# A change to a kernel

A Trainium2 kernel in raw Bass. Each change is traced through the code before it is run; then its result is given, and at the end why.

## The inputs

From the reference program:

~~~python
D_MODEL = 1024
BATCH = 1
SEQ = 512
DEPTH = 1
GRID_W = 64
CTX_LEN = 256
RET_HEADS = 4
RET_DK = 128
RET_DV = 128
RET_CHUNK = 128
GLA_HEADS = 4
GLA_DK = 64
GLA_DV = 128
GLA_RANK = 16
GLA_TAU = 16.0
GLA_CHUNK = 64
RET_WIDTH = RET_HEADS * RET_DV
GLA_WIDTH = GLA_HEADS * GLA_DV
D_MIX = RET_WIDTH + GLA_WIDTH
D_FF = 2816
N_MOD = 9
ROPE_BASE = 10000.0
EPS = 1e-6
IN_WIDTHS = (RET_HEADS * RET_DK, RET_HEADS * RET_DK, RET_WIDTH, RET_WIDTH,
             GLA_HEADS * GLA_DK, GLA_HEADS * GLA_DK, GLA_WIDTH, GLA_WIDTH, GLA_RANK, GLA_RANK)
IN_COLS = sum(IN_WIDTHS)
IN_SPLITS = tuple(int(v) for v in np.cumsum(IN_WIDTHS)[:-1])
N_ATTN_HEADS = 8
HEAD_DIM = 64
ATTN_WIDTH = N_ATTN_HEADS * HEAD_DIM
N_RG_BLOCKS = 8
RG_WIDTH = 512
RG_BLOCK = RG_WIDTH // N_RG_BLOCKS
MIX_WIDTH = ATTN_WIDTH + RG_WIDTH
IN_COLS_2 = 3 * ATTN_WIDTH + 2 * RG_WIDTH
DILATED_PATTERNS = ((128, 1), (512, 4), (2048, 16))
BAND_BLOCK = 64
ROPE_THETA = 10000.0
CONV_WIDTH = 4
RG_C = 8.0
def setup_inputs(seed=0):
    out = dict(first_inputs(seed))
    for name, value in second_inputs(seed + 1).items():
        if name != "x":
            out[name + "_2"] = value
    return out
def setup_inputs(seed=0):
    import zlib
    import numpy as np
    out = dict(_drawn_inputs(seed))
    spreads = {}
    factors = {'norm1_w': 5.843,
     'ret_norm_w': 6.61,
     'gla_norm_w': 6.976,
     'norm3_w': 6.271,
     'rg_a_b_2': 8.0,
     'rg_x_b_2': 8.0,
     'norm_cross_g_2': 8.0,
     'norm_mem_g_2': 6.988,
     'norm_mlp_g_2': 5.491}
    for name, (base, spread) in spreads.items():
        noise = np.random.default_rng([zlib.crc32(name.encode()), seed]).standard_normal(out[name].shape)
        drawn = base * np.exp(spread * noise) if base else spread * noise
        out[name] = jnp.asarray(drawn.astype(out[name].dtype))
    for name, factor in factors.items():
        out[name] = (out[name] * factor).astype(out[name].dtype)
    return out
~~~

## The kernel

This version passes the check below. Parts that the changes do not touch are left out, as marked.

~~~python
import math
from contextlib import ExitStack
import numpy as np
import concourse.bass as bass
from concourse import mybir
P = 128
D = 1024
KC = D // P
LAT, CTX = 512, 256
TOK = LAT + CTX
HALF = TOK // 2
DFF = 2816
FF = DFF // P
FF_GROUPS = (8, 8, 6)
assert sum(FF_GROUPS) == FF
DFF2 = 4096
NMOD = 9
EPS = 1e-6
RING = 4
PANEL = KC * P
# ... lines 21 to 27 stand in the diff
P_FFN1 = 0
P_WIN = P_FFN1 + N_FFN
P_WOUT = P_WIN + 28
P_FFN2 = P_WOUT + 8
P_WIN2 = P_FFN2 + N_FFN
P_WOUT2 = P_WIN2 + 28
# ... lines 34 to 36 left out
N_PANELS = P_MLP + 2 * DFF2 // P
assert all(p % RING == 0 for p in (P_WIN, P_WOUT, P_FFN2, P_WIN2, P_WOUT2, P_CQ, P_CO, P_MLP, N_PANELS))
VEC_WIDTHS = dict(norm1_w=8, norm2_w=8, norm3_w=8, final_norm_w=8, norm_mix_g_2=8, norm_cross_g_2=8, norm_mem_g_2=8,
                  norm_mlp_g_2=8, norm_final_g_2=8, ada_b=72, ret_norm_w=4, gla_norm_w=4, gla_gate_b_f=2,
# ... lines 41 to 60 left out
SCORE_BANKS = (0, 1, 6, 7)
# ... lines 62 to 65 left out
LT = LAT // P
HEADS = 4
# ... lines 68 to 75 left out
def build(nc, x_t, ctx_t, cond, ada_t, vecs, panels, lr_w, gate_w, decays, rope_grid, u_tab, level_masks, diag2, ident_h,
          ada_p, cond_t, mem_t, positions, rope_pp_h, window_bias, rg_w, out):
# ... lines 78 to 80 left out
    with ExitStack() as stack:
        KB = 1024
        origin = -(-nc.sbuf_base // 64) * 64
        def at(name, cols, offset, dt=f32, rows=P):
            return nc.alloc_sbuf_tensor_at(name, [rows, cols], dt, offset=origin + offset)
        R_RAW, R_HI, R_LO, R_XL, R_XC, R_H, R_G = 0, 16 * KB, 32 * KB, 48 * KB, 64 * KB, 72 * KB, 120 * KB
        R_TMP, R_ADA, R_VEC = 168 * KB, 180 * KB, 202 * KB
        raw = at("raw", RING * PANEL, R_RAW)
        whi = at("whi", RING * PANEL, R_HI, f32r)
        wlo = at("wlo", RING * PANEL, R_LO, f32r)
        x_lat = at("x_lat", KC * LAT, R_XL)
        x_ctx = at("x_ctx", KC * CTX, R_XC)
        h_hi = at("h_hi", KC * TOK, R_H, f32r)
        h_lo = at("h_lo", KC * TOK, R_H + 24 * KB, f32r)
        g_hi = at("g_hi", KC * TOK, R_G, f32r)
        g_lo = at("g_lo", KC * TOK, R_G + 24 * KB, f32r)
        rdiag = at("rdiag", TOK, R_G)
# ... lines 98 to 107 stand in the diff
        scales = at("scales", 5 * KC, R_VEC + 1408)
        gates = at("gates", 4 * KC, R_VEC + 1664)
        eps_zero = at("eps_zero", 2, R_VEC + 1792)
        eps_t, zero_t = eps_zero[:, 0:1], eps_zero[:, 1:2]
        head_rms = at("head_rms", 2 * LT, R_VEC + 2336)
# ... lines 113 to 116 left out
        ident = at("ident", P, R_VEC + 5440)
        rq = at("rq", HEADS * LAT, R_G)
        rk = at("rk", HEADS * TOK, R_G + 8 * KB)
        rg = at("rg", HEADS * LAT, R_G + 20 * KB)
        gg = at("gg", HEADS * LAT, R_G + 28 * KB)
        gf = at("gf", 2 * TOK, R_G + 36 * KB)
        gb = at("gb", 2 * TOK, R_G + 42 * KB)
# ... lines 124 to 128 left out
        gk = at("gk", 2 * TOK, R_TMP)
        rope_tmp = at("rope_tmp", LAT, R_TMP + 6 * KB)
        rope_cs = at("rope_cs", 2 * LAT, R_TMP + 8 * KB)
# ... lines 132 to 136 left out
        o_hi = at("o_hi", KC * LAT, R_H, f32r)
        o_lo = at("o_lo", KC * LAT, R_H + 16 * KB, f32r)
        decay_f = at("decay_f", UW + 640, R_H + 16 * KB)
        decay_b = at("decay_b", UW + 640, R_H + 40 * KB)
        s_ring = [at(f"s_ring{b}", LAT, R_H + (22 + 24 * b) * KB) for b in range(2)]
        u_sb = at("u_sb", UW, R_TMP + 8 * KB)
        o_sb = at("o_sb", LAT, R_TMP + 6 * KB)
        o_sq = at("o_sq", LAT, R_ADA + 20 * KB)
        o_pair = [o_sb, at("o_pair1", LAT, R_TMP + 10 * KB)]
        f_pair = [o_sq, at("f_pair1", LAT, R_ADA + 16 * KB)]
        s_gla = at("s_gla", 2 * TILES * LAT, R_G)
        ctx_k = [at(f"ctx_k{hp}", 2 * CTX, R_G + (12 + 12 * hp) * KB) for hp in range(2)]
        q_lv = at("q_lv", 2 * LAT, R_ADA)
        k_lv = at("k_lv", 2 * LAT, R_ADA + 4 * KB)
        d_lv = at("d_lv", 4 * LAT, R_H + 32 * KB)
        cum = at("cum", 4 * LAT, R_H + 40 * KB)
        suf = at("suf", LAT, R_TMP + 8 * KB)
        masks = at("masks", 7 * P, R_XC, i32)
        diag2_sb = at("diag2_sb", P, R_XC + 3584)
        lsig = at("lsig", 16, R_VEC + 1568)
        nlsig = at("nlsig", 4, R_VEC + 1632)
        ls_tmp = at("ls_tmp", 4 * 16, R_TMP + 11 * KB)
        aq = at("aq", 4 * LAT, R_G)
        ak = at("ak", 4 * LAT, R_G + 8 * KB)
        av = at("av", LT * 512, R_G + 16 * KB)
        ru = at("ru", 4 * LAT, R_G + 24 * KB)
        ry = at("ry", 4 * LAT, R_G + 32 * KB)
        ck = at("ck", HEADS * CTX, R_G + 40 * KB)
        cv = at("cv", 2 * 512, R_G + 44 * KB)
        pos_i = at("pos_i", LAT, R_TMP, i32)
        angle = at("angle", LAT, R_TMP + 2 * KB)
        turns = at("turns", LAT, R_TMP + 4 * KB)
        cs2 = at("cs2", 2 * LAT, R_TMP + 8 * KB)
# ... lines 170 to 174 left out
        prob_t = [at("prob_t0", 2 * LT * LAT, R_H + 32 * KB), at("prob_t1", 2 * LT * LAT, R_G + 24 * KB)]
# ... lines 176 to 181 left out
        rg_h = at("rg_h", 2 * LAT, R_TMP)
        ps = stack.enter_context(nc.psum_tensor("ps", [P, 8 * 512], f32))
        def bank(b, n=512, c0=0):
            return ps[:, b * 512 + c0:b * 512 + c0 + n]
        sems = {}
        def sem(name):
            sems[name] = stack.enter_context(nc.semaphore(name))
            return sems[name]
        raw_ready = [sem(f"raw_ready{s}") for s in range(RING)]
        hi_done, lo_done, panel_done = sem("hi_done"), sem("lo_done"), sem("panel_done")
        ada_ready = [sem(f"ada_ready{s}") for s in range(ADA_RING)]
# ... lines 193 to 199 stand in the diff
        silu_done, up_evac, ghi_done, g_ready, down_evac = (sem(n) for n in ("silu_done", "up_evac", "ghi_done", "g_ready", "down_evac"))
        sq_ready, sum_done, stats_ready, root_ready, diag_ready, rstd_ready, xn_ready, hhi_done, h_ready = (
            sem(n) for n in ("sq_ready", "sum_done", "stats_ready", "root_ready", "diag_ready", "rstd_ready", "xn_ready", "hhi_done",
                             "h_ready"))
        out_done = sem("out_done")
        small_loaded = sem("small_loaded")
        mem_loaded, pos_loaded, win2_evac, cs_arg, cs_ready, rope2_done, bias_loaded, rg_loaded, cq_evac = (
            sem(n) for n in ("mem_loaded", "pos_loaded", "win2_evac", "cs_arg", "cs_ready", "rope2_done", "bias_loaded", "rg_loaded", "cq_evac"))
        a_scores, a_max, a_exp, a_prob, a_trans, a_copied, a_values = (
            sem(n) for n in ("a_scores", "a_max", "a_exp", "a_prob", "a_trans", "a_copied", "a_values"))
        rg_conv, rg_gates, rg_sig, rg_la, rg_exp, rg_v, rg_root, rg_hid = (
            sem(n) for n in ("rg_conv", "rg_gates", "rg_sig", "rg_la", "rg_exp", "rg_v", "rg_root", "rg_hid"))
        ls_exp, lsig_ready = sem("ls_exp"), sem("lsig_ready")
        lr_lo_done = sem("lr_lo_done")
        lr_split, lr_pe, lr_act, gate_act, gate_dve = (sem(n) for n in ("lr_split", "lr_pe", "lr_act", "gate_act", "gate_dve"))
        win_evac, rope_loaded, rope_done, u_loaded, masks_loaded = (
            sem(n) for n in ("win_evac", "rope_loaded", "rope_done", "u_loaded", "masks_loaded"))
        arg_ready, exp_ready, s_ready, s_evac, pv_done = (sem(n) for n in ("arg_ready", "exp_ready", "s_ready", "s_evac", "pv_done"))
        o_ready, o_copied, mean_ready, o_centred, osq_ready, var_ready, oroot_ready, o_scaled, ohi_done, mix_ready = (
            sem(n) for n in ("o_ready", "o_copied", "mean_ready", "o_centred", "osq_ready", "var_ready", "oroot_ready",
                             "o_scaled", "ohi_done", "mix_ready"))
        means_ready = sem("means_ready")
        cum_ready, hdiag_ready, spread_ready = sem("cum_ready"), sem("hdiag_ready"), sem("spread_ready")
        d_ready, x_ready, qk_ready, unit_ready, unit_dve, unit_act, ctx_arg, ctx_exp = (
            sem(n) for n in ("d_ready", "x_ready", "qk_ready", "unit_ready", "unit_dve", "unit_act", "ctx_arg", "ctx_exp"))
        block = stack.enter_context(nc.Block())
# ... lines 226 to 235 left out
        def vcol(name, j=0, n=1):
            return vec[:, VEC_AT[name] + j:VEC_AT[name] + j + n]
        def mod(row, part):
            c = (row * NMOD + part) * KC
            return mods[:, c:c + KC]
# ... lines 241 to 249 left out
        def md(row, part):
            return lambda kc: mods[:, (row * NMOD + part) * KC + kc:(row * NMOD + part) * KC + kc + 1]
        def vc(name):
            return lambda kc: vcol(name, kc)
        norms = [Norm(0, TOK, (sc(0), sc(1)), (md(0, 0), md(1, 0))),
# ... lines 255 to 261 left out
        H_BEFORE = [sum(8 for m in norms[:n] if not m.last) for n in range(9)]
# ... lines 263 to 276 left out
        def ada_before(n):
            return ADA_FIRST + sum(ADA_PER_PAIR[m] * FF_GROUPS[m] // 2 for m in range(n))
        def ada_rows(n, k):
            k0 = ada_before(n)
            return sum(r * (ada_before(m + 1) - ada_before(m)) for m, r in enumerate(ADA_ROWS[:n])) + 2 * ADA_FIRST + ADA_ROWS[n] * (k - k0)
# ... lines 282 to 285 left out
        SELF = attention_items(8, aq, ak, av, DH, LAT, 0, 0, 12)
# ... lines 287 to 308 left out
        def unit_bank(u, a):
            return 4 * ((u + 1) % 2) + 2 * a
        def scores_of(a):
            return s_gla[:, a * TILES * LAT:(a + 1) * TILES * LAT].rearrange("p (j i) -> p j i", j=TILES)
        @block.sync
# ... lines 314 to 320 stand in the diff
            sp.dma_start(ident[:, :], ident_h).then_inc(small_loaded, 16)
# ... lines 322 to 332 stand in the diff
                    sp.dma_start(raw[:, s * PANEL:(s + 1) * PANEL],
                                 panels[ds(i * RING + s, 1)].rearrange("a p n -> (a p) n")).then_inc(raw_ready[s], 16)
            for kc in range(KC):
                sp.wait_ge(xn_ready, 7 * KC + kc + 1)
                sp.dma_start(out[0, :, kc * LAT:(kc + 1) * LAT], x_lat[:, kc * LAT:(kc + 1) * LAT]).then_inc(out_done, 16)
            sp.wait_ge(out_done, 16 * KC)
        @block.gpsimd
        def _(pool):
            def gla_distances():
                for hp in range(2):
                    pool.wait_ge(cum_ready, hp + 1)
                    for u in range(1, TOP + 1):
# ... lines 345 to 348 left out
                        for d in range(2):
                            c = (d if h < P else 2 + d) * LAT
                            src = cum[:, c:c + LAT].rearrange("p (n h) -> p n h", h=2 * h)
                            ref = src[:, :, h - 1 + d:h + d].broadcast_to([P, LAT // (2 * h), 2 * h])
                            o = (2 * (u % 2) + d) * LAT
                            ins = pool.tensor_tensor(d_lv[:, o:o + LAT].rearrange("p (n h) -> p n h", h=2 * h), src, ref, ALU.subtract)
                        ins.then_inc(d_ready, 1)
# ... lines 356 to 361 stand in the diff
                pool.tensor_tensor(wlo[:, sl], raw[:, sl], whi[:, sl].bitcast(f32), ALU.subtract).then_inc(lo_done, 1)
            with pool.Fori(0, P_WOUT // RING) as i:
                for s in range(RING):
                    low_part(s, i * RING + s)
            low_part(0, P_WOUT)
# ... lines 367 to 374 left out
        def _(act):
            chain = [0]
            def link(ins):
                chain[0] += 1
                ins.then_inc(act_chain, 1)
                act.wait_ge(act_chain, chain[0])
            def round_panel(s, turn, p_done=None):
                act.wait_ge(raw_ready[s], turn * 16)
                if p_done is not None:
                    act.wait_ge(panel_done, done(p_done))
                sl = slice(s * PANEL, (s + 1) * PANEL)
                act.activation(whi[:, sl], raw[:, sl], ACT.Copy).then_inc(hi_done, 1)
# ... lines 387 to 400 left out
            def square_both(kc):
# ... lines 402 to 409 left out
                act.activation(scaled[:, 0:LAT], x, ACT.Square, scale=vcol("final_norm_w", kc))
                act.activation(scaled[:, LAT:TOK], mem, ACT.Square).then_inc(sq_ready, 1)
            def norm(m):
                if m.n == 4:
                    act.wait_ge(means_ready, 1)
                    act.activation(rms[:, :], rms[:, :], ACT.Sqrt).then_inc(root_ready, 2)
                else:
# ... lines 417 to 422 stand in the diff
                    return
                for kc in range(KC):
                    act.wait_ge(xn_ready, m.xn0 + kc + 1)
                    b = (kc % 2) * TOK
                    for j, (_, n, c0, _) in enumerate(m.segs()):
                        o = h_hi[:, h_at(kc, c0):h_at(kc, c0) + n]
                        if m.B is None:
                            ins = act.activation(o, prod[:, b + c0:b + c0 + n], ACT.Copy)
# ... lines 431 to 433 left out
            def hidden_up(G):
# ... lines 435 to 437 left out
                with act.Fori(0, G["g"] // f_per) as i:
                    for u in range(f_per):
                        if G["layer"] == 0 and (u == 0 or ADA_PER_PAIR[G["n"]] == 6):
                            for j in range(ADA_RING):
                                k = ada_before(G["n"]) + i * ADA_PER_PAIR[G["n"]] + u * ADA_RING + j
                                act.wait_ge(ada_used, ada_rows(G["n"], k - ADA_RING + 1))
                                act.dma_start(ada_w[:, j * D:(j + 1) * D],
                                              ada_t[ds(k, 1)].rearrange("a p n -> (a p) n")).then_inc(ada_ready[j], 16)
# ... lines 446 to 452 left out
                        src, dst = bank(b0, T), act_a[:, b:b + T]
                        act.activation(dst, src, ACT.Silu if G["gated"] else ACT.Relu).then_inc(silu_done, 1)
                        act.wait_ge(up_evac, f + 3)
                        fo = (i * f_per + u) * TOK
                        act.activation(g_hi[:, ds(fo, T)], prod[:, b:b + T], ACT.Copy).then_inc(ghi_done, 1)
            def hidden_down(G):
                if G["last"]:
                    outputs_and_squares(G["p_down"], norms[(1, 3, 7)[G["layer"]]])
# ... lines 461 to 475 left out
            def head_out(j):
# ... lines 477 to 479 left out
                act.activation(o_sb[:, :], bank(2), ACT.Copy).then_inc(o_copied, 1)
# ... lines 481 to 483 left out
            def head_root(j):
                act.wait_ge(var_ready, j + 1)
                act.activation(o_sq[:, :], bank(4), ACT.Sqrt, bias=eps_t, scale=float(D // P)).then_inc(oroot_ready, 1)
            def head_hi(j):
# ... lines 488 to 490 left out
                src = rg[:, j * LAT:(j + 1) * LAT]
                act.activation(o_hi[:, j * LAT:(j + 1) * LAT], src, ACT.Copy).then_inc(ohi_done, 1)
            def gate_step(n):
                if n == 0:
                    act.wait_ge(lr_pe, 1)
                    for b, c0, nn in token_cols(TOK):
                        ins = act.activation(lr_t[:, c0:c0 + nn], ps[0:LR_COLS, (5 + 2 * b) * 512:(5 + 2 * b) * 512 + nn], ACT.Copy)
                    ins.then_inc(lr_act, 1)
                elif 2 <= n < 6:
# ... lines 500 to 503 left out
                    for b in range(2):
                        ins = act.activation(gate_y[:, b * HALF:(b + 1) * HALF], bank(1 + 4 * hp + 2 * b, HALF), ACT.Identity,
                                             bias=vcol(("gla_gate_b_f", "gla_gate_b_b")[d], hp))
# ... lines 507 to 513 left out
            def projected(n, b):
# ... lines 515 to 518 left out
                if kind == "rq":
                    act.activation(rq[:, j * LAT:(j + 1) * LAT], bank(b), ACT.Copy, scale=P ** -0.5).then_inc(win_evac, 1)
                elif kind in ("rk", "gk"):
                    j = first - 20 if kind == "gk" else j
                    dst = (rk if kind == "rk" else gk)[:, j * TOK:(j + 1) * TOK]
                    act.activation(dst, bank(b, TOK), ACT.Copy).then_inc(win_evac, 1)
                elif kind == "gq":
                    j = first - 22
                    act.activation(gq[:, j * LAT:(j + 1) * LAT], bank(b), ACT.Copy, scale=64 ** -0.5).then_inc(win_evac, 1)
                elif kind in ("rg", "gg"):
                    dst = (rg if kind == "rg" else gg)[:, j * LAT:(j + 1) * LAT]
                    act.activation(dst, bank(b), ACT.Silu).then_inc(win_evac, 1)
                else:
# ... lines 532 to 534 left out
                    for t in range(TILES):
                        dst = lat[:, t * 512:(t + 1) * 512] if t < LT else ctx[:, (t - LT) * 512:(t - LT + 1) * 512]
                        ins = act.activation(dst, bank(V_BANKS[kind][t]), ACT.Copy)
                    ins.then_inc(win_evac, 1)
            def input_projection():
# ... lines 540 to 542 left out
                act.activation(lr_hi[:, :], lr_raw[:, :], ACT.Copy).then_inc(lr_split, 1)
# ... lines 544 to 598 left out
            def unit_copy(hp, u):
                for m in ((-1,) if u == 2 else (TOP - 1,) if u == TOP else ()) + ((TOP,) if u == TOP else ()):
# ... lines 601 to 605 left out
                    for a in range(2):
# ... lines 607 to 613 left out
                        else:
                            for t in range(LT):
                                o = (t ^ 1) * P
                                ins = act.activation(S[:, t, o:o + P], bank(b, P, t * P), ACT.Copy)
                    ins.then_inc(unit_act, 1)
            def pair_out(hp):
                for a in range(2):
# ... lines 621 to 625 left out
                    act.activation(o_pair[a][:, :], bank(5 + 2 * a), ACT.Copy).then_inc(o_copied, 1)
                    act.activation(f_pair[a][:, :], bank(5 + 2 * a), ACT.Square).then_inc(osq_ready, 1)
            def pair_root(hp):
                act.wait_ge(var_ready, HEADS + hp + 1)
                act.activation(head_rms[:, :], bank(5, 2 * LT), ACT.Sqrt, bias=eps_t, scale=float(D // P)).then_inc(oroot_ready, 1)
            def pair_hi(hp):
                for a in range(2):
                    j = HEADS + 2 * hp + a
                    act.wait_ge(o_scaled, j + 1)
                    act.activation(o_hi[:, j * LAT:(j + 1) * LAT], o_pair[a][:, :], ACT.Copy).then_inc(ohi_done, 1)
            def input_projection2():
                act.wait_ge(h_ready, H_BEFORE[5])
                act.dma_start(pos_i[:, :], positions.partition_broadcast(P)).then_inc(pos_loaded, 16)
                act.dma_start(rg_sb[:, :], rg_w).then_inc(rg_loaded, 16)
                for n, (kind, first, n_p) in enumerate(WIN2):
# ... lines 641 to 644 left out
                    if kind in ("q", "k", "u"):
                        dst = {"q": aq, "k": ak, "u": ru}[kind]
                        act.activation(dst[:, j * LAT:(j + 1) * LAT], bank(b), ACT.Copy).then_inc(win2_evac, 1)
                    elif kind == "y":
                        act.activation(ry[:, j * LAT:(j + 1) * LAT], bank(b), ACT.Gelu_apprx_tanh).then_inc(win2_evac, 1)
                    elif kind == "ck":
                        act.activation(ck[:, j * CTX:(j + 1) * CTX], bank(b, CTX), ACT.Copy).then_inc(win2_evac, 1)
                    else:
                        dst = av if kind == "v" else cv
                        for t, vb in enumerate(V_BANKS[kind]):
                            ins = act.activation(dst[:, t * 512:(t + 1) * 512], bank(vb), ACT.Copy)
# ... lines 656 to 665 left out
            def rg_step(c, step):
                if step == 0:
# ... lines 668 to 670 left out
                    for z in range(2):
                        sl = slice(z * LAT, (z + 1) * LAT)
                        act.activation(rg_r[:, sl], bank(1 + 4 * z), ACT.Sigmoid, bias=vcol("rg_a_b_2", 4 * z + c))
                        ins = act.activation(rg_i[:, sl], bank(3 + 4 * z), ACT.Sigmoid, bias=vcol("rg_x_b_2", 4 * z + c))
# ... lines 675 to 682 left out
            def rg_split():
                act.wait_ge(panel_done, done(P_WOUT2 - 1))
                for c in range(4):
                    act.activation(o_hi[:, (4 + c) * LAT:(5 + c) * LAT], ru[:, c * LAT:(c + 1) * LAT], ACT.Copy).then_inc(ohi_done, 1)
            def exponential(A, n):
# ... lines 688 to 693 left out
                src = row if A is SELF else bank(SCORE_BANKS[n % 4], A["keys"])
                act.activation(row, src, ACT.Exp, bias=stat[:, sl:sl + 1], scale=float(A["dk"]) ** -0.5,
                               accum_out=stat[:, P_BUFS + sl:P_BUFS + sl + 1]).then_inc(a_exp, 1)
            def transposed(A, m):
# ... lines 698 to 701 left out
                act.activation(dst[:, 0:kt, it * P:(it + 1) * P], bank(2 + m % 2, kt * P).rearrange("p (j i) -> p j i", j=kt),
                               ACT.Copy).then_inc(a_copied, 1)
            def merged(A, c):
                act.wait_ge(a_values, 2 * c + 2 if A is SELF else A["h0"] + c + 1)
                act.activation(o_hi[:, c * LAT:(c + 1) * LAT], bank(4 + c % 2), ACT.Copy).then_inc(ohi_done, 1)
# ... lines 707 to 731 left out
            def cross_queries():
                for j in range(4):
                    q = P_CQ + j + 2
                    round_panel(q % RING, q // RING + 1, q - RING)
                    act.wait_ge(panel_done, done(P_CQ + j))
                    act.activation(aq[:, j * LAT:(j + 1) * LAT], bank(2 * j), ACT.Copy).then_inc(cq_evac, 1)
            act.wait_ge(vec_loaded, 16)
            act.wait_ge(small_loaded, 80)
            link(act.activation(lsig[:, 8:16], vcol("rg_lambda_2", 0, 8), ACT.Copy))
# ... lines 741 to 753 stand in the diff
            norm(norms[1])
            input_projection()
            retention()
            gla()
            outputs_and_squares(P_WOUT, norms[2])
            norm(norms[2])
# ... lines 760 to 764 left out
            norm(norms[4])
# ... lines 766 to 768 left out
            outputs_and_squares(P_WOUT2, norms[5])
            norm(norms[5])
            cross_queries()
            cross_attention()
            for c, q in enumerate(range(P_CO + 2, P_CO + 6)):
                round_panel(q % RING, q // RING + 1, q - RING)
                if c:
                    square(norms[6], 2 * c - 2)
                    square(norms[6], 2 * c - 1)
            square(norms[6], KC - 2)
            square(norms[6], KC - 1)
            norm(norms[6])
# ... lines 781 to 783 left out
            norm(norms[7])
        @block.vector
        def _(dve):
            chain = [0]
            def link(ins):
                chain[0] += 1
                ins.then_inc(dve_chain, 1)
                dve.wait_ge(dve_chain, chain[0])
            def ada_products(k, w, rows, rows_done):
                for r in range(rows):
                    dve.wait_ge(ada_used, rows_done + r)
                    dve.scalar_tensor_tensor(out=ada_prod[:, :], in0=w, scalar=1.0, in1=cond_b[:, r * D:(r + 1) * D], op0=ALU.mult,
                                             op1=ALU.mult, accum_out=mods[:, ds(r * NMOD * KC + k, 1)]).then_inc(ada_used, 1)
            def ada_chunk(k, s, turn, rows, rows_done):
                dve.wait_ge(ada_ready[s], turn * 16)
                ada_products(k, ada_w[:, s * D:(s + 1) * D], rows, rows_done)
            def add_bias(parts, rows):
                n = (parts[1] - parts[0]) * KC
                for r in range(rows):
                    c = (r * NMOD + parts[0]) * KC
                    link(dve.tensor_tensor(mods[:, c:c + n], mods[:, c:c + n], vcol("ada_b", parts[0] * KC, n), ALU.add))
            def norm_scale(j, row, part, w):
                link(dve.scalar_tensor_tensor(scales[:, j * KC:(j + 1) * KC], mod(row, part), 1.0, vcol(w, 0, KC), ALU.add, ALU.mult))
# ... lines 807 to 817 left out
            def diagonal_of(dst, c0, n):
                eye = ident[:, :].rearrange("p (o i) -> p o i", o=1).broadcast_to([P, n, P])
                r = rms[:, c0:c0 + n].rearrange("p (t o) -> p t o", o=1).broadcast_to([P, n, P])
                return dve.scalar_tensor_tensor(dst[:, 0:n * P].rearrange("p (t i) -> p t i", i=P), eye, float(D), r, ALU.mult, ALU.mult)
            def token_factors(m):
                if m.n == 4:
                    link(dve.tensor_tensor(scales[:, 0:KC], vcol("final_norm_w", 0, KC), vcol("norm_mix_g_2", 0, KC), ALU.mult))
                    dve.wait_ge(stats_ready, 5)
                    link(dve.tensor_scalar(rms[:, 0:LT], bank(4, LT), EPS, None, ALU.add))
                    dve.scalar_tensor_tensor(rms[:, LT:2 * LT], rms[:, 0:LT], EPS, bank(4, LT, LT), ALU.mult, ALU.add)
                    dve.tensor_scalar(rms[:, 2 * LT:LT + TILES], bank(4, 2, 2 * LT), EPS, None, ALU.add).then_inc(means_ready, 1)
                    dve.wait_ge(root_ready, 5)
                    link(dve.reciprocal(rms[:, :], rms[:, :]))
                    diagonal_of(rdiag, LT, TILES).then_inc(diag_ready, 1)
                    diagonal_of(rdiag_x, 0, LT).then_inc(diag_ready, 1)
                    return
                n = m.T // P
                dve.wait_ge(root_ready, m.n + 1)
                link(dve.reciprocal(rms[:, 0:n], rms[:, 0:n]))
                diagonal_of(rdiag, 0, n).then_inc(diag_ready, 1)
            def norm(m):
                if m.n:
                    token_factors(m)
                dve.wait_ge(rstd_ready, 4 if m.n == 4 else m.n + 1)
                for kc in range(KC + 1):
# ... lines 843 to 849 left out
                    if kc > 0 and not m.last:
# ... lines 851 to 854 left out
                        for j, (_, n, c0, _) in enumerate(m.segs()):
                            sl = slice(h_at(k, c0), h_at(k, c0) + n)
                            src = prod[:, b + c0:b + c0 + n]
                            if m.B is None:
                                ins = dve.tensor_tensor(h_lo[:, sl], src, h_hi[:, sl].bitcast(f32), ALU.subtract)
                            else:
                                ins = dve.scalar_tensor_tensor(h_lo[:, sl], src, m.B[j](k), h_hi[:, sl].bitcast(f32),
# ... lines 862 to 864 left out
                if m.n == 4:
                    dve.wait_ge(rstd_ready, 5)
                    for kc in range(KC):
                        x = x_lat[:, kc * LAT:(kc + 1) * LAT]
                        dve.scalar_tensor_tensor(x, x, vcol("final_norm_w", kc), bank(5), ALU.mult, ALU.mult).then_inc(xn_ready, 1)
# ... lines 870 to 894 left out
            def hidden_down(G):
                T = G["T"]
# ... lines 897 to 947 left out
            def head_centre(j):
                dve.wait_ge(mean_ready, j + 1)
                dve.scalar_tensor_tensor(o_sb[:, :], bank(3), -float(D // P), o_sb[:, :], ALU.mult, ALU.add).then_inc(o_centred, 1)
# ... lines 951 to 963 left out
            def head_lo(j):
                dve.wait_ge(ohi_done, j + 1)
                sl = slice(j * LAT, (j + 1) * LAT)
                src = rg[:, sl] if j < HEADS else o_pair[j % 2][:, :]
                dve.tensor_tensor(o_lo[:, sl], src, o_hi[:, sl].bitcast(f32), ALU.subtract).then_inc(mix_ready, 1)
# ... lines 969 to 1063 left out
            def gla():
# ... lines 1065 to 1081 left out
                def masked(hp, u):
# ... lines 1083 to 1087 left out
                    for a in range(2):
                        c0 = a * TILES * LAT
                        dst = s_gla[:, c0:c0 + LT * (LAT + P)].rearrange("p (t i) -> p t i", t=LT)[:, :, 0:P]
                        src = bank(unit_bank(u, a)).rearrange("p (t i) -> p t i", t=LT)
# ... lines 1092 to 1210 left out
            def rg_convolution():
                link(dve.tensor_scalar(rg_c[:, :], lsig[:, 8:16], -8.0, None, ALU.mult))
                for c in range(4):
                    dve.wait_ge(win2_evac, c + 1)
                    u_in, o = ru[:, c * LAT:(c + 1) * LAT], uc[:, c * LAT:(c + 1) * LAT]
                    w = [vcol("conv_w_2", 4 * k + c) for k in range(4)]
                    link(dve.tensor_scalar(o, u_in, w[2], vcol("conv_b_2", c), ALU.mult, ALU.add))
# ... lines 1218 to 1249 left out
            dve.sem_inc(g_ready, 2)
            dve.sem_inc(down_evac, KC)
            dve.wait_ge(vec_loaded, 16)
            dve.wait_ge(small_loaded, 80)
            log_sigmoids()
# ... lines 1255 to 1276 stand in the diff
                    dve.wait_ge(ada_used, ada_rows(0, ada_before(1)))
                    add_bias((2, 3), 2)
                    for r in range(2):
                        link(dve.tensor_scalar(gates[:, r * KC:(r + 1) * KC], mod(r, 2), 0.5, None, ALU.mult))
                hidden_down(G)
            dve.wait_ge(ada_used, ada_rows(2, ada_before(3)))
            add_bias((3, 9), 1)
            link(dve.tensor_tensor(mods[:, 72 + 24:72 + 40], mods[:, 72 + 24:72 + 40], vcol("ada_b", 24, 16), ALU.add))
# ... lines 1285 to 1289 left out
            norm(norms[1])
# ... lines 1291 to 1293 left out
            residual(P_WOUT, 3 * KC, 2, norms[2])
            norm(norms[2])
# ... lines 1296 to 1298 left out
            norm(norms[4])
# ... lines 1300 to 1303 left out
            residual(P_WOUT2, 7 * KC, None, norms[5])
            norm(norms[5])
            attention(CROSS)
            for o in range(KC):
# ... lines 1308 to 1311 left out
                if o:
                    add_squares(norms[6], o)
            norm(norms[6])
# ... lines 1315 to 1317 left out
            norm(norms[7])
        @block.tensor
        def _(pe):
# ... lines 1321 to 1324 left out
            def panel_product(s, banks, act_hi, act_lo, cols, n_k=KC, ready=None, off=0, at_=h_at):
                for kc in range(n_k):
                    if ready is not None:
                        pe.wait_ge(*ready(kc))
                    w = slice(s * PANEL + (off + kc) * P, s * PANEL + (off + kc + 1) * P)
# ... lines 1330 to 1335 left out
            def first_pair(p0, banks, h_base, cols):
                for c in range(2):
                    pe.wait_ge(lo_done, p0 + c + 1)
                for kc in range(KC):
                    pe.wait_ge(h_ready, h_base + kc + 1)
                    for c in range(2):
                        w = slice(c * PANEL + kc * P, c * PANEL + (kc + 1) * P)
# ... lines 1343 to 1348 left out
            def norm(m):
                if m.n == 0:
                    pe.wait_ge(consts, 3)
                pe.wait_ge(sum_done, (m.n + 1) * (KC - 1))
                if m.n == 4:
                    for t in range(LT + TILES):
                        src = act_a[:, t * P:(t + 1) * P] if t < LT else prod[:, TOK + (t - LT) * P:TOK + (t - LT + 1) * P]
                        ins = pe.matmul(bank(4, 1, t), src, ones_k[:, 0:1], start=True, stop=True)
# ... lines 1357 to 1364 left out
                    ins = pe.matmul(bank(4, 1, t), act_a[:, t * P:(t + 1) * P], ones_k[:, 0:1], start=True, stop=True)
                ins.then_inc(stats_ready, 1)
                pe.wait_ge(diag_ready, m.n + 1)
                for j, (_, n, c0, _) in enumerate(m.segs()):
                    ins = pe.matmul(bank(6 + j, n), ones_k[:, :], rdiag[:, c0:c0 + n], start=True, stop=True)
# ... lines 1370 to 1381 stand in the diff
                f_per = RING // per_f
                def panel(i, s):
                    u = s // per_f
                    if s % per_f == 0:
                        pe.wait_ge(up_evac, G["f0"] + i * f_per + u + 1)
                        pe.wait_ge(down_evac, G["o0"] + KC - (2 if u == 0 else 0))
# ... lines 1388 to 1406 left out
            def panel_rows(s, k, banks, tiles=TILES, t0=0, first=False, last=False):
                for c in range(2):
                    for t in range(tiles):
                        a = slice(h_at(k + c, (t0 + t) * P), h_at(k + c, (t0 + t) * P) + P)
                        w = slice(s * PANEL + c * 512, s * PANEL + (c + 1) * 512)
# ... lines 1412 to 1421 left out
            def gate_step(n):
                if n == 1:
                    pe.wait_ge(lr_lo_done, 1)
                    for kc in range(KC):
                        w = slice(kc * LR_COLS, (kc + 1) * LR_COLS)
                        for j, (wt, a) in enumerate(((lr_hi, h_hi), (lr_hi, h_lo), (lr_lo, h_hi))):
                            for b, c0, nn in token_cols(TOK):
                                ins = pe.matmul(ps[0:LR_COLS, (5 + 2 * b) * 512:(5 + 2 * b) * 512 + nn], wt[:, w],
# ... lines 1430 to 1443 left out
            def project(n, b0, last_use):
                kind, first, n_p = WIN[n]
                T = TOK if kind in ("rk", "gk") else LAT
# ... lines 1447 to 1597 left out
            def transposes(A, m):
# ... lines 1599 to 1602 left out
                for t in range(A["keys"] // P):
                    ins = pe.transpose(bank(2 + m % 2, P, t * P), prob_row(N, P, t * P), ident[:, :])
                ins.then_inc(a_trans, 1)
            def self_attention():
                pe.wait_ge(win2_evac, len(WIN2))
                pe.wait_ge(rope2_done, 8)
                def values(j):
# ... lines 1610 to 1612 left out
                    for t in range(LT):
                        for e in range(2):
                            r = slice(64 * e, 64 * e + 64)
                            v = av[:, t * 512 + (2 * j + e) * DH:t * 512 + (2 * j + e + 1) * DH]
                            ins = pe.matmul(ps[r, (4 + j % 2) * 512:(5 + j % 2) * 512], v, prob_cols(SELF, 2 * j + e)[:, t * LAT:(t + 1) * LAT],
# ... lines 1618 to 1669 left out
            def residual(p0, o0, a_hi, a_lo, n_k, ready):
                with pe.Fori(0, KC // RING) as i:
                    for c in range(RING):
                        pe.wait_ge(down_evac, o0 + i * RING + c + RING + 1)
                        pe.wait_ge(lo_done, p0 + i * RING + c + 1)
# ... lines 1675 to 1683 stand in the diff
            norm(norms[1])
            input_projection()
            retention()
            gla()
            residual(P_WOUT, 3 * KC, o_hi, o_lo, KC, lambda kc: (mix_ready, kc + 1))
            norm(norms[2])
# ... lines 1690 to 1692 left out
            norm(norms[4])
# ... lines 1694 to 1696 left out
            norm(norms[5])
# ... lines 1698 to 1700 left out
            norm(norms[6])
# ... lines 1702 to 1704 left out
            norm(norms[7])
# ... lines 1706 to 1711 left out
def shape_tables():
    tok = np.arange(LAT)
    freqs = 10000.0 ** (-np.arange(32) / 32)
    angle = np.zeros((P, LAT))
    sign = np.zeros((P, 1))
    for p, d in enumerate(rotary_order(2, 32)):
        pos = (tok // 64) if d < 64 else (tok % 64)
        angle[p] = pos * np.float32(freqs[d % 32])
        sign[p] = -1.0 if d % 64 < 32 else 1.0
    rope_grid = np.concatenate([np.cos(angle), sign * np.sin(angle)], axis=1)
    p = np.arange(P)[:, None]
    u_tab = np.arange(UW)[None, :] - 384 - p
    i = np.arange(P)[None, :]
    level_masks = np.concatenate([((p // (2 * h) == i // (2 * h)) & (p // h != i // h)) for h in LEVELS], axis=1)
    return {"rope_grid": rope_grid.astype(np.float32), "u_tab": u_tab.astype(np.float32),
            "level_masks": level_masks.astype(np.int32), "diag2": (2.0 * np.eye(P)).astype(np.float32),
            "ident": np.eye(P, dtype=np.float32)}
def window_tables():
    inv_freq = np.float32(10000.0) ** (-np.arange(32, dtype=np.float32) / np.float32(32))
    order = rotary_order(1, 32) * 2
    pp = np.array([[inv_freq[d % 32], -1.0 if d < 32 else 1.0] for d in order], np.float32)
    i, j = np.arange(LAT)[:, None], np.arange(LAT)[None, :]
    times = sum(((i - j) % dil == 0) & (abs(i - j) <= window // 2) for window, dil in ((128, 1), (512, 4), (2048, 16)))
    bias = np.where(times > 0, np.log(np.maximum(times, 1)) * DH ** 0.5, -1e30)
    bias = bias.reshape(LT, P, LAT).transpose(1, 0, 2).reshape(P, LT * LAT)
    return {"rope_pp_h": pp, "window_bias": bias.astype(np.float32)}
def kernel(**inputs):
    import concourse.bacc as bacc
    from concourse.bass_utils import run_bass_kernel_spmd
    def feature_major(a):
        return np.ascontiguousarray(a.reshape(a.shape[0], KC, P).transpose(2, 1, 0).reshape(P, -1))
    def columns(a):
        return a.reshape(-1, P).T
    a = {k: np.asarray(v) for k, v in inputs.items()}
    vecs = np.zeros((P, N_VEC), np.float32)
    for name, n in VEC_WIDTHS.items():
        v = a[name]
        if name == "conv_w_2":
            v = v.reshape(4, 4 * P)
        vecs[:, VEC_AT[name]:VEC_AT[name] + n] = columns(v)
    panels = np.zeros((N_PANELS, P, PANEL), np.float32)
    at = [0]
    def put(w, k0, n_k, c0):
        block = w[k0 * P:(k0 + n_k) * P, c0:c0 + P].reshape(n_k, P, P).transpose(1, 0, 2)
        panels[at[0], :, 0:n_k * P] = block.reshape(P, n_k * P)
# ... lines 1757 to 1766 left out
    def put_rows(w, c0):
        for k in range(0, KC, 2):
            block = w[k * P:(k + 2) * P, c0:c0 + 512].reshape(2, P, 512).transpose(1, 0, 2)
            panels[at[0]] = block.reshape(P, PANEL)
# ... lines 1771 to 1774 left out
    rotated = [w[:, c0:c0 + 512].reshape(D, HEADS, P)[:, :, rotary_order(2, 32)].reshape(D, 512) for c0 in (0, 512)]
# ... lines 1776 to 1793 left out
    for c0 in (0, 512):
        rot = w2[:, c0:c0 + 512].reshape(D, 8, DH)[:, :, rotary_order(1, 32)].reshape(D, 512)
# ... lines 1796 to 1806 left out
    for o in range(0, KC, 2):
        for e in range(2):
            block = a["w_co_2"][0][:, (o + e) * P:(o + e + 1) * P].reshape(4, P, P).transpose(1, 0, 2)
            panels[at[0], :, e * 512:(e + 1) * 512] = block.reshape(P, 512)
# ... lines 1811 to 1818 left out
    rg_w = np.zeros((P, 2, 2, 4, P), np.float32)
    for z in range(2):
        for g, name in enumerate(("rg_a_w_2", "rg_x_w_2")):
            for n in range(8):
                r = slice(64 * (n % 2), 64 * (n % 2) + 64)
                rg_w[r, z, g, n // 2, r] = a[name][0, z, n]
    cond = np.concatenate([a["c"][0], a["c_ctx"]])
    lr_w, gate_w = np.zeros((P, KC, LR_COLS), np.float32), np.zeros((LR_COLS, 256), np.float32)
# ... lines 1827 to 1833 stand in the diff
        "cond": cond,
        "ada_t": np.ascontiguousarray(a["ada_w"][0].T.reshape(NMOD * KC, P, D)),
        "vecs": vecs,
        "panels": panels,
        "lr_w": lr_w.reshape(P, KC * LR_COLS),
        "gate_w": gate_w,
        "decays": np.concatenate([a["ret_decay_f"][0], a["ret_decay_b"][0]]),
        **shape_tables(),
        "ada_p": ada_p,
        "cond_t": np.ascontiguousarray(cond.reshape(2, KC, P).transpose(2, 1, 0).reshape(P, 2 * KC)),
        "mem_t": feature_major(a["mem_2"][0]),
        "positions": np.ascontiguousarray(a["positions_2"][0]),
        **window_tables(),
        "rg_w": rg_w.reshape(P, 16 * P),
# ... lines 1848 to 1854 left out
    return np.ascontiguousarray(got.reshape(P, KC, LAT).transpose(2, 1, 0).reshape(1, LAT, D))
~~~

## The check

Each version is built for the chip and then run in the instruction-level simulator with its race detector on. The run must end, and the outputs must be finite and agree with the reference within bounds. A version can fail by a data race, a semaphore race, a deadlock, NaN or inf, wrong values, a read of memory that it has not written, or a refusal by the build. The simulator fills memory that was never written with NaN and refuses most reads of bytes that still belong to an earlier tile.

## Change 1, to the kernel above

~~~diff
--- before.py
+++ after.py
@@ -21,7 +21,9 @@
 ADA_RING = 3
 ADA_FIRST = 18
 ADA_PER_PAIR = (3, 6, 6)
-ADA_PE = 9
+ADA_PE = 16
+ADA_COLS = ADA_PE * P
+ADA_TILES = ADA_COLS // 512
 ADA_ROWS = (2, 2, 1)
 assert ADA_FIRST + sum(n * g // 2 for n, g in zip(ADA_PER_PAIR, FF_GROUPS)) == NMOD * KC
 N_FFN = sum(2 * g + KC for g in FF_GROUPS)
@@ -98,10 +100,13 @@
         rdiag_x = at("rdiag_x", LAT, R_G + 3 * KB)
         act_a = at("act_a", 2 * TOK, R_TMP)
         prod = at("prod", 2 * TOK, R_TMP + 6 * KB)
-        ada_f = [at(f"ada_f{k}", PANEL, R_H + 4 * k * KB if k < 12 else R_G + (24 + 4 * (k - 12)) * KB) for k in range(ADA_FIRST)]
+        ada_f = [at(f"ada_f{kc}", ADA_COLS, R_H + 8 * kc * KB if kc < 6 else R_G + (24 + 8 * (kc - 6)) * KB) for kc in range(KC)]
+        ada_x = [at(f"ada_x{k}", D, R_G + (40 + 4 * k) * KB) for k in range(ADA_FIRST - ADA_PE)]
+        ada_row = at("ada_row", 512, R_G + 6 * KB)
         ada_w = at("ada_w", ADA_RING * D, R_ADA)
         cond_b = at("cond_b", 2 * D, R_ADA + 12 * KB)
         cond_s = at("cond_s", 2 * KC, R_TMP + 10 * KB)
+        cond_w = at("cond_w", 32 * KC, R_TMP + 10 * KB + 128)
         ada_prod = at("ada_prod", D, R_ADA + 20 * KB, bf16)
         vec = at("vec", N_VEC, R_VEC)
         mods = at("mods", 2 * NMOD * KC, R_VEC + 800)
@@ -193,7 +198,9 @@
         ada_used = sem("ada_used")
         x_loaded, vec_loaded, cond_loaded, consts = sem("x_loaded"), sem("vec_loaded"), sem("cond_loaded"), sem("consts")
         cond_ready = sem("cond_ready")
-        ada_loaded = [sem(f"ada_loaded{g}") for g in range(ADA_FIRST)]
+        ada_loaded = [sem(f"ada_loaded{kc}") for kc in range(KC)]
+        adax_loaded = [sem(f"adax_loaded{k}") for k in range(ADA_FIRST - ADA_PE)]
+        ada_rows_done, ada_copied = sem("ada_rows_done"), sem("ada_copied")
         condt_loaded, condt_ready, ada_mods = sem("condt_loaded"), sem("condt_ready"), sem("ada_mods")
         act_chain, dve_chain = sem("act_chain"), sem("dve_chain")
         mods_ready = sem("mods_ready")
@@ -314,7 +321,6 @@
         def _(sp):
             sp.dma_start(vec[:, :], vecs).then_inc(vec_loaded, 16)
             sp.dma_start(cond_s[:, :], cond_t).then_inc(condt_loaded, 16)
-            sp.dma_start(cond_b[:, :], cond.partition_broadcast(P)).then_inc(cond_loaded, 16)
             sp.dma_start(lsig[:, 0:8], decays.partition_broadcast(P)).then_inc(small_loaded, 16)
             sp.dma_start(lr_raw[:, :], lr_w).then_inc(small_loaded, 16)
             sp.dma_start(gate_sb[:, :], gate_w).then_inc(small_loaded, 16)
@@ -322,11 +328,16 @@
             sp.dma_start(rope_pp[:, :], rope_pp_h).then_inc(small_loaded, 16)
             sp.dma_start(x_lat[:, :], x_t).then_inc(x_loaded, 16)
             sp.dma_start(x_ctx[:, :], ctx_t).then_inc(x_loaded, 16)
-            for k in range(ADA_PE):
-                sp.dma_start(ada_f[k][:, :], ada_p[k]).then_inc(ada_loaded[k], 16)
-                sp.dma_start(ada_f[ADA_PE + k][:, :], ada_t[ADA_PE + k]).then_inc(ada_loaded[ADA_PE + k], 16)
-            for s in range(RING):
+            for kc in range(KC):
+                if kc == KC - 2:
+                    for s in range(2):
+                        sp.dma_start(raw[:, s * PANEL:(s + 1) * PANEL], panels[s]).then_inc(raw_ready[s], 16)
+                sp.dma_start(ada_f[kc][:, :], ada_p[kc]).then_inc(ada_loaded[kc], 16)
+            for s in range(2, RING):
                 sp.dma_start(raw[:, s * PANEL:(s + 1) * PANEL], panels[s]).then_inc(raw_ready[s], 16)
+            sp.dma_start(cond_b[:, :], cond.partition_broadcast(P)).then_inc(cond_loaded, 16)
+            for k in range(ADA_FIRST - ADA_PE):
+                sp.dma_start(ada_x[k][:, :], ada_t[ADA_PE + k]).then_inc(adax_loaded[k], 16)
             with sp.Fori(1, N_PANELS // RING) as i:
                 for s in range(RING):
                     sp.wait_ge(lo_done, (i - 1) * RING + s + 1)
@@ -356,6 +367,7 @@
             pool.memset(ones_k[:, :], 1.0 / D).then_inc(consts, 1)
             pool.memset(eps_t, EPS).then_inc(consts, 1)
             pool.memset(zero_t, 0.0).then_inc(consts, 1)
+            pool.memset(cond_w[:, :], 0.0).then_inc(consts, 1)
             def low_part(s, p):
                 pool.wait_ge(hi_done, p + 1)
                 sl = slice(s * PANEL, (s + 1) * PANEL)
@@ -417,6 +429,8 @@
                     act.wait_ge(stats_ready, m.n + 1)
                     act.activation(rms[:, 0:m.T // P], bank(4, m.T // P), ACT.Sqrt, bias=eps_t).then_inc(root_ready, 1)
                 if m.n == 0:
+                    act.wait_ge(ada_rows_done, 1)
+                    act.activation(ada_row[:, :], bank(5), ACT.Copy).then_inc(ada_copied, 1)
                     round_panel(0, 1)
                     round_panel(1, 1)
                 if m.last:
@@ -741,13 +755,14 @@
             link(act.activation(ls_tmp[:, 0:16], lsig[:, :], ACT.Abs))
             act.activation(ls_tmp[:, 0:16], ls_tmp[:, 0:16], ACT.Exp, scale=-1.0).then_inc(ls_exp, 1)
             act.wait_ge(condt_loaded, 16)
-            act.activation(cond_s[:, :], cond_s[:, :], ACT.Silu).then_inc(condt_ready, 1)
-            act.wait_ge(cond_loaded, 16)
-            act.activation(cond_b[:, :], cond_b[:, :], ACT.Silu).then_inc(cond_ready, 1)
-            act.wait_ge(consts, 3)
+            act.wait_ge(consts, 4)
+            act.activation(cond_w[:, :].rearrange("p (k c) -> p k c", c=32)[:, :, 0:2], cond_s[:, :].rearrange("p (k r) -> p k r", r=2),
+                           ACT.Silu).then_inc(condt_ready, 1)
             for kc in range(KC):
                 square(norms[0], kc)
             norm(norms[0])
+            act.wait_ge(cond_loaded, 16)
+            act.activation(cond_b[:, :], cond_b[:, :], ACT.Silu).then_inc(cond_ready, 1)
             for G in GROUPS[0:3]:
                 hidden_up(G)
                 hidden_down(G)
@@ -1255,22 +1270,20 @@
             dve.sem_inc(ada_used, 2 * ADA_PE)
             for kc in range(1, KC):
                 add_squares(norms[0], kc)
-            dve.wait_ge(cond_ready, 1)
-            for k in range(ADA_PE, ADA_FIRST):
-                if k == ADA_PE + 2:
-                    token_factors(norms[0])
-                dve.wait_ge(ada_loaded[k], 16)
-                ada_products(k, ada_f[k][:, :], 2, 2 * k)
-            dve.wait_ge(ada_used, 2 * ADA_FIRST)
-            dve.wait_ge(ada_mods, 2)
+            token_factors(norms[0])
+            dve.wait_ge(ada_mods, 1)
             for r in range(2):
                 c = r * NMOD * KC
-                src = bank(5, 2 * ADA_PE).rearrange("p (k r) -> p k r", r=2)[:, :, r]
-                link(dve.tensor_copy(mods[:, c:c + ADA_PE], src))
-            add_bias((0, 2), 2)
+                src = bank(4).rearrange("p (q j x) -> p j q x", q=4, j=ADA_TILES)[:, :, :, r]
+                link(dve.tensor_tensor(mods[:, c:c + ADA_PE].rearrange("p (j q) -> p j q", q=4), src,
+                                       vcol("ada_b", 0, ADA_PE).rearrange("p (j q) -> p j q", q=4), ALU.add))
             norm_scale(0, 0, 1, "norm1_w")
             norm_scale(1, 1, 1, "norm1_w")
             norm(norms[0])
+            dve.wait_ge(cond_ready, 1)
+            for k in range(ADA_FIRST - ADA_PE):
+                dve.wait_ge(adax_loaded[k], 16)
+                ada_products(ADA_PE + k, ada_x[k][:, :], 2, 2 * (ADA_PE + k))
             for G in GROUPS[0:3]:
                 hidden_up(G)
                 if G["n"] == 0:
@@ -1370,12 +1383,17 @@
                 ins.then_inc(rstd_ready, 1)
             def first_modulation(k0, k1):
                 pe.wait_ge(condt_ready, 1)
-                for k in range(k0, k1):
-                    pe.wait_ge(ada_loaded[k], 16)
-                    for kc in range(KC):
-                        ins = pe.matmul(bank(5, 2, 2 * k), ada_f[k][:, kc * P:(kc + 1) * P], cond_s[:, 2 * kc:2 * kc + 2],
-                                        start=kc == 0, stop=kc == KC - 1)
-                ins.then_inc(ada_mods, 1)
+                for kc in range(k0, k1):
+                    pe.wait_ge(ada_loaded[kc], 16)
+                    for j in range(ADA_TILES):
+                        ins = pe.matmul(ps[32 * j:32 * j + 32, 5 * 512:6 * 512], cond_w[:, kc * 32:(kc + 1) * 32],
+                                        ada_f[kc][:, j * 512:(j + 1) * 512], start=kc == 0, stop=kc == KC - 1)
+                if k1 == KC:
+                    ins.then_inc(ada_rows_done, 1)
+                    pe.wait_ge(ada_copied, 1)
+                    for q in range(4):
+                        ins = pe.transpose(bank(4, P, q * P), ada_row[:, q * P:(q + 1) * P], ident[:, :])
+                    ins.then_inc(ada_mods, 1)
             def hidden_up(G, h_base):
                 cols = token_cols(G["T"])
                 per_f = 2 if G["gated"] else 1
@@ -1675,9 +1693,9 @@
                         panel_product(c, 2 * c, a_hi, a_lo, token_cols(LAT), n_k=n_k, ready=ready if c == 0 else None,
                                       at_=merged_at).then_inc(panel_done, 1)
             pe.sem_inc(panel_done, RING)
-            first_modulation(0, 3)
+            first_modulation(0, KC // 2)
             norm(norms[0])
-            first_modulation(3, ADA_PE)
+            first_modulation(KC // 2, KC)
             for G in GROUPS[0:3]:
                 hidden_up(G, 0)
                 hidden_down(G)
@@ -1827,7 +1845,7 @@
     for d, name in enumerate(("gla_gate_w_f", "gla_gate_w_b")):
         lr_w[:, :, 32 * d:32 * d + 16] = w[:, 3584 + 16 * d:3600 + 16 * d].reshape(KC, P, 16).transpose(1, 0, 2)
         gate_w[32 * d:32 * d + 16] = a[name][0]
-    ada_p = np.stack([a["ada_w"][0][:, k * P:(k + 1) * P].reshape(KC, P, P).transpose(1, 0, 2).reshape(P, PANEL) for k in range(ADA_PE)])
+    ada_p = np.ascontiguousarray(a["ada_w"][0][:, :ADA_COLS].reshape(KC, P, ADA_COLS))
     arrays = {
         "x_t": feature_major(a["x"][0]),
         "ctx_t": feature_major(a["ctx"][0]),
~~~

### Trace

1. Hunks in order.
- Constants: ADA_PE 9→16, ADA_COLS = 2048, ADA_TILES = 4.
- SBUF: ada_f becomes eight tiles of 8 KB, and ada_x (two of 4 KB), ada_row (2 KB) and cond_w (256 f32 columns) are added.
- Semaphores: ada_loaded[8], adax_loaded[2], ada_rows_done, ada_copied.
- Sync queue: cond_b loads later, ada_f interleaves with panels 0 and 1, then ada_x.
- Pool: a memset of cond_w, a fourth increment of consts.
- ACT norm 0: copies bank 5 to ada_row.
- ACT start: Silu of cond_s into cond_w; Silu of cond_b moves after norm 0.
- DVE: token_factors first, then mods from bank 4; two ada_x chunks after norm 0.
- PE: modulation rows in bank 5 on four quadrants, then four transposes into bank 4.
- PE calls are split at kc = 4; the host lays out ada_p as [8, 128, 2048].

2. SBUF of the big tiles. ada_f[0..5] sits at R_H + 0..48 KB, which ends at R_G (72 + 48 = 120 KB). ada_f[6] is R_G + 24..32 KB, ada_f[7] R_G + 32..40 KB. ada_x[0] is R_G + 40..44 KB and ada_x[1] R_G + 44..48 KB, which ends at R_TMP = 168 KB. ada_row is R_G + 6..8 KB; rdiag occupies 0..3 KB and rdiag_x 3..5 KB. These printed tiles that are live in the first norm are disjoint.

3. Does the small tile cond_w fit where it is put? `cond_w = at("cond_w", 32 * KC, R_TMP + 10 * KB + 128)` has 256 f32 = 1024 bytes. Its range from R_TMP is 10368..11392. cond_s is 10240..10304, so it is clear of that. But `ls_tmp = at("ls_tmp", 4 * 16, R_TMP + 11 * KB)` is 64 f32 = 256 bytes at 11264..11520. The two share 11264..11392, which is cond_w columns 224..255 (the whole kc = 7 block) and ls_tmp columns 0..31. The two are `alloc_sbuf_tensor_at` tensors at fixed offsets, so the sharing is real.

4. Who touches those bytes first?
- Pool: `pool.memset(cond_w[:, :], 0.0).then_inc(consts, 1)`, after three other memsets, with no printed wait before it.
- ACT: waits `vec_loaded, 16` and `small_loaded, 80`, then `link(act.activation(ls_tmp[:, 0:16], lsig[:, :], ACT.Abs))`, then Exp in place with `.then_inc(ls_exp, 1)`.
ls_tmp columns 0..15 are bytes 11264..11328, equal to cond_w columns 224..239. The ACT wait that covers the memset, `act.wait_ge(consts, 4)`, stands after both of these. small_loaded is raised by the sync queue's DMAs (lsig, lr_raw, gate_sb, ident, rope_pp: five times 16), none of which waits for Pool. So the Pool memset and the ACT Abs write have no semaphore path in either direction. The architecture page of the Trainium skill says engines run in parallel and synchronize only through semaphores, and that unsynchronized access to the same memory is a hazard.

5. Is a later ordering enough? After consts reaches 4 the Silu writes `cond_w ... [:, :, 0:2]`; for kc = 7 that is columns 224 and 225, which are ls_tmp columns 0 and 1. DVE runs `log_sigmoids()` from the exponentials signalled by ls_exp; its body is left out, so the exact reads are not asserted. Between ls_exp and the Silu, ACT's printed waits are condt_loaded and consts, neither raised by DVE. So any DVE read of ls_tmp[0:2] is unordered with the Silu as well, and it could take a Silu value in place of exp(-|decay|). The memset race of step 4 does not depend on this.

6. Does prod matter too? prod is R_TMP + 6..12 KB, and covers cond_w in its second half. Its printed writes for norm 0 come after `dve.wait_ge(ada_mods, 1)`, which follows the transposes and so all matmuls that read cond_w. The norm body and square are partly left out; no finding rests there.

7. Modulation on PE. For kc = 0..3 before norm and 4..7 after, j = 0..3 writes `ps[32 * j:32 * j + 32, 5 * 512:6 * 512]`, stationary [128, 32], moving [128, 512]. Each j is its own quadrant of bank 5 with its own start at kc = 0, so the zero regions do not cross; the PSUM page makes them bank × quadrant. All 128 rows of bank 5 are written, so ada_row is full. `ins.then_inc(ada_rows_done, 1)` is on the last matmul, and matmuls complete in program order.

8. Could bank 4 clash between the stats and the transposes? The stats are read by ACT's Sqrt, then DVE's reciprocal, then PE waits diag_ready in norm. The transposes also wait `ada_copied, 1`, which comes after the Sqrt on ACT. Closed by the diag_ready wait. The transposes read ident; ACT waited for small_loaded 80 before condt_ready, which PE waits on.

9. Indices in the mods copy. Output column 512j + 128q + p gives k = 4j + q, with its row at bank 4 column 128q + 32j + r. The view `"p (q j x) -> p j q x"` with x = 32 and index r picks that, and the destination `"p (j q)"` puts it at 4j + q. The bias takes the same view. One PSUM tensor input, one SBUF input, f32 SBUF output: legal. Columns 16 and 17 come from ada_x, and add_bias((2, 3), 2) covers 16..23 later.

10. Can ACT, PE and DVE wait in a circle? ACT gives root_ready, DVE gives diag_ready, PE runs rstd and then rows kc 4..7, ACT copies, PE transposes, DVE proceeds. ACT then rounds panels 0 and 1, whose DMAs are queued before ada_f[6]. ACT's wait on xn_ready follows DVE's norm, which does not need cond_ready; cond_ready comes after ACT's norm, and DVE waits for it after its own norm. ada_used starts at 32 by `sem_inc(ada_used, 2 * ADA_PE)`, and rows 32..35 match `2 * (ADA_PE + k)`. No cycle appears.

11. Weighing. The placement puts the last 128 bytes of cond_w on the first 128 bytes of ls_tmp. The Pool memset and ACT's Abs/Exp writes to those bytes have no order on any schedule, and the race detector is on. Possible damage to the log-sigmoids would be wrong values, but the unordered accesses are met earlier, in the opening instructions. The forecast is a data race on cond_w against ls_tmp.

Verdict before the run: it fails with a data race (chance of passing: 4 in 100).

### Result

The version failed with a data race.

~~~text
RaceCondition: Single-core race (core 0)
WRITE(ls_tmp_131) without proper synchronization with prior op WRITE(cond_w_76) which is Pool instruction #8, but this WRITE is only synchronized with Pool instructions through #4.
Prior Instruction I-257 :  PL Memset out=[dt.float32@cond_w_76_set:[[256, 128], [1, 256]]] mode=Const constant=0  update:S[consts]++1
Current Instruction I-377 : ACT Activation wait:S[act_chain]>=1 out=[dt.float32@ls_tmp_131_set:[[64, 128], [1, 16]]] in=[dt.float32@lsig_129_set:[[16, 128], [1, 16]], 0, 1, 0] func=ActivationFunctionType.Abs  update:S[act_chain]++1
~~~

## Trying a fix

Step 3 found it: the Pool memset of `cond_w` and the ACT `Abs` write to `ls_tmp` named in the message meet in the 128 bytes from `R_TMP + 11 * KB`. The tiles need disjoint bytes; starting `ls_tmp` 128 bytes later, where `cond_w` ends, supplies them.

~~~diff
--- before.py
+++ after.py
@@ -161,5 +161,5 @@
         lsig = at("lsig", 16, R_VEC + 1568)
         nlsig = at("nlsig", 4, R_VEC + 1632)
-        ls_tmp = at("ls_tmp", 4 * 16, R_TMP + 11 * KB)
+        ls_tmp = at("ls_tmp", 4 * 16, R_TMP + 11 * KB + 128)
         aq = at("aq", 4 * LAT, R_G)
         ak = at("ak", 4 * LAT, R_G + 8 * KB)
~~~

`cond_w` keeps bytes 10368..11392 from `R_TMP`, and `ls_tmp` takes 11392..11648, inside the second half of `prod`, which ends at 12288. The memset and the later Silu then miss it. The new risk is a left-out tile used early in 11520..11648, or a later fault in the modulation path that the race hid. The printed waits and indices of that path hold, so a pass is likely. Chance of passing: 86 in 100.

The patched version passed the check.

The run confirms that disjoint bytes end the race and that the modulation path shows no fault in the simulator; the patched version was not run on a chip. The patch cures the fault: it adds no wait, and gives up no part of the change and no overlap of work. The forecast's early tile in the left-out lines was only a possibility, and the pass shows no fault from one.

## Why change 1 failed

Different engines are ordered only through semaphores. That rule is in the Trainium skill's architecture page, and it covers any two tiles placed by offset over the same bytes. What kept the lines safe before the change was the placement: no cond_w existed, and cond_s ends at 10304, short of ls_tmp. On a chip a late memset could therefore lose the Abs or Exp values (not run).

The trace in hindsight. The forecast was right. Steps 3 and 4 decided it; their 128 shared bytes and columns 224 to 239 recount correctly.

Step 6 is false in "Its printed writes for norm 0 come after": no printed line writes prod in norm 0. The printed uses, such as `src = prod[:, b + c0:b + c0 + n]`, read it, so that close rested on left-out lines.

Step 5's second hazard, the Silu into ls_tmp columns 0 and 1 against DVE, rests on the left-out body of `log_sigmoids`. The patched version does not have it, because the tiles are disjoint there.

The pass of the patched version leaves the transposes, the mods view and the wait cycle of steps 7 to 10 with no fault found in the simulator.

To carry over. When a change places a new tile at a fixed SBUF offset, compute its end in bytes and compare it with every tile in that region, small scratch included; where two overlap, check that semaphore waits or explicit drains order each write to the shared bytes against every other access to them, the same engine's included, and that no value in them is overwritten while it is still needed.
